# A change to a kernel

A Trainium2 kernel in raw Bass. Each change is traced through the code before it is run; then its result is given, and at the end why.

## The inputs

From the reference program:

~~~python
D_MODEL = 1024
BATCH = 1
SEQ = 2048
DEPTH = 2
HEAD_DIM = 64
SB_HEADS = 6
RET_HEADS = 6
MEM_HEADS = 4
MEM_TOKENS = 256
SB_WIDTH = SB_HEADS * HEAD_DIM
RET_WIDTH = RET_HEADS * HEAD_DIM
MEM_WIDTH = MEM_HEADS * HEAD_DIM
MIX_WIDTH = SB_WIDTH + RET_WIDTH + MEM_WIDTH
IN_WIDTH = 4 * SB_WIDTH + 4 * RET_WIDTH + 2 * MEM_WIDTH
Q_BLOCK = 128
RET_CHUNK = 128
ROPE_BASE = 10000.0
EPS = 1e-6
kernel_name = "hybrid_stickbreaking_retention_memory"
_drawn_inputs = setup_inputs
def setup_inputs(seed: int = 0) -> dict:
    key = jax.random.key(seed)
    ks = jax.random.split(key, 12)
    f32 = jnp.float32
    x = jax.random.normal(ks[0], (BATCH, SEQ, D_MODEL), f32)
    mem = jax.random.normal(ks[1], (BATCH, MEM_TOKENS, D_MODEL), f32)
    offsets = jax.random.randint(ks[2], (BATCH, 1), 0, 1024, dtype=jnp.int32)
    positions = (jnp.arange(SEQ, dtype=jnp.int32)[None, :] + offsets).astype(jnp.int32)
    norm_g = 1.0 + 0.02 * jax.random.normal(ks[3], (DEPTH, D_MODEL), f32)
    w_in = jax.random.normal(ks[4], (DEPTH, D_MODEL, IN_WIDTH), f32) * D_MODEL ** -0.5
    w_out = jax.random.normal(ks[5], (DEPTH, MIX_WIDTH, D_MODEL), f32) * MIX_WIDTH ** -0.5
    mem_norm_g = 1.0 + 0.02 * jax.random.normal(ks[6], (DEPTH, D_MODEL), f32)
    w_mem_kv = jax.random.normal(ks[7], (DEPTH, D_MODEL, 2 * MEM_WIDTH), f32) * D_MODEL ** -0.5
    mem_q_norm_g = 1.0 + 0.02 * jax.random.normal(ks[8], (DEPTH, HEAD_DIM), f32)
    mem_k_norm_g = 1.0 + 0.02 * jax.random.normal(ks[9], (DEPTH, HEAD_DIM), f32)
    ret_norm_g = 1.0 + 0.02 * jax.random.normal(ks[10], (DEPTH, RET_WIDTH), f32)
    return {"x": x, "mem": mem, "positions": positions, "norm_g": norm_g, "w_in": w_in,
            "w_out": w_out, "mem_norm_g": mem_norm_g, "w_mem_kv": w_mem_kv,
            "mem_q_norm_g": mem_q_norm_g, "mem_k_norm_g": mem_k_norm_g, "ret_norm_g": ret_norm_g}
def setup_inputs(seed=0):
    import zlib
    import numpy as np
    out = dict(_drawn_inputs(seed))
    spreads = {}
    factors = {'mem_norm_g': 8.0, 'mem_q_norm_g': 8.0, 'mem_k_norm_g': 8.0, 'ret_norm_g': 5.699}
    for name, (base, spread) in spreads.items():
        noise = np.random.default_rng([zlib.crc32(name.encode()), seed]).standard_normal(out[name].shape)
        drawn = base * np.exp(spread * noise) if base else spread * noise
        out[name] = __import__('jax').numpy.asarray(drawn.astype(out[name].dtype))
    for name, factor in factors.items():
        out[name] = (out[name] * factor).astype(out[name].dtype)
    return out
~~~

## The kernel

This version passes the check below. Parts that the changes do not touch are left out, as marked.

~~~python
from contextlib import ExitStack
import numpy as np
import concourse.bass as bass
from concourse import mybir
F32 = mybir.dt.float32
F32R = mybir.dt.float32r
BF16 = mybir.dt.bfloat16
I32 = mybir.dt.int32
ALU = mybir.AluOpType
ACT = mybir.ActivationFunctionType
AX = mybir.AxisListType
P = 128
D_MODEL = 1024
SEQ = 2048
DEPTH = 2
HD = 64
SB_HEADS, RET_HEADS, MEM_HEADS = 6, 6, 4
MEM_TOKENS = 256
IN_WIDTH = (4 * SB_HEADS + 4 * RET_HEADS + 2 * MEM_HEADS) * HD
# ... lines 20 to 22 left out
TILES = SEQ // P
SPAN = 512
SPANS = SEQ // SPAN
NBLK = IN_WIDTH // P
SBP, RETP, MEMP = SB_HEADS // 2, RET_HEADS // 2, MEM_HEADS // 2
# ... lines 28 to 31 left out
SBV = len(ORDER)
ORDER += range(_SB + 2 * SBP, _SB + 3 * SBP)
RETV = len(ORDER)
# ... lines 35 to 51 left out
def constants():
# ... lines 53 to 59 left out
    for h in range(RET_HEADS):
        c[:, C_DEC + h * P:C_DEC + (h + 1) * P] = np.where(gap >= 0, np.exp(lg[h] * np.maximum(gap, 0)), 0) * HD ** -0.5
        c[:, C_KD + h] = np.exp(lg[h] * (P - 1 - i)) * HD ** -0.5
        rows = slice((h % 2) * HD, (h % 2 + 1) * HD)
        c[rows, C_QD + h // 2 * P:C_QD + (h // 2 + 1) * P] = np.exp(lg[h] * (i + 1))[None, :]
        c[rows, C_CD + h // 2] = np.exp(lg[h] * P)
# ... lines 66 to 70 left out
def build(nc, x, mem, positions, norm_g, w_in, w_out, mem_norm_g, w_mem_kv, mem_q_norm_g, mem_k_norm_g,
          ret_norm_g, consts, out):
    proj = nc.dram_tensor("proj", (NBLK * P, SEQ), F32, kind="Internal").ap()
# ... lines 74 to 88 left out
class Phase:
# ... lines 90 to 99 left out
    def sem(self, name):
        s = self.stack.enter_context(self.nc.semaphore(f"{self.name}_{name}"))
        self.sems.append(s)
        return s
# ... lines 104 to 112 left out
def prologue(nc, cst, x_in, x_run, mem, positions, mem_norm_g, w_mem_kv, gq, gk, consts, rotary, mem_k, mem_v):
# ... lines 114 to 117 left out
    with Phase(nc, "pro") as ph:
# ... lines 119 to 140 left out
        cst_in, pos_in, mem_in, g_in, qk_in = (ph.sem(n) for n in ("cst_in", "pos_in", "mem_in", "g_in", "qk_in"))
        w_loaded = [ph.sem(f"w_loaded{l}") for l in range(DEPTH)]
        x_copied, stored = ph.sem("x_copied"), ph.sem("stored")
        table_ready, table_stored = ph.sem("table_ready"), ph.sem("table_stored")
        sq_ready, root_ready, turned, kv_ready, k_turned = (
            ph.sem(n) for n in ("sq_ready", "root_ready", "turned", "kv_ready", "k_turned"))
        dve, act = ph.sem("dve"), ph.sem("act")
        var_ready, rows_ready, cols_ready, kn_ready, out_ready, ang_ready = (
            ph.sem(n) for n in ("var_ready", "rows_ready", "cols_ready", "kn_ready", "out_ready", "ang_ready"))
# ... lines 150 to 175 left out
        def _(pool):
            pool.wait_ge(mem_in, 16)
            for i in range(4):
                rows = slice(i * SEQ // 4, (i + 1) * SEQ // 4)
                pool.dma_start(x_run[rows, :], x_in[rows, :]).then_inc(x_copied, 16)
# ... lines 181 to 295 left out
def project(nc, cst, layer, x_run, norm_g, w_in, rotary, proj, proj_lo):
    XR = 4
    PAIRS = NBLK // 2
    with Phase(nc, "prj") as ph:
# ... lines 300 to 306 left out
        var, y, t, lv = (ph.sb(n, [P, TILES]) for n in ("var", "y", "t", "lv"))
# ... lines 308 to 314 left out
        x_loaded = [ph.sem(f"x_loaded{i}") for i in range(XR)]
        w_loaded = [ph.sem(f"w_loaded{i}") for i in range(2)]
        g_loaded, table_loaded = ph.sem("g_loaded"), ph.sem("table_loaded")
        stored = [ph.sem(f"stored{c}") for c in range(SPANS)]
        lo_stored = [ph.sem(f"lo_stored{c}") for c in range(SPANS)]
        squared, var_ready, log_ready, root_ready, dve, x_scaled = (
            ph.sem(n) for n in ("squared", "var_ready", "log_ready", "root_ready", "dve", "x_scaled"))
        x_turned, hg_ready, hi_ready, lo_ready = (ph.sem(n) for n in ("x_turned", "hg_ready", "hi_ready", "lo_ready"))
        whi_ready, wlo_ready, acc_ready, evacuated, copied, sig_ready, rotated = (
            ph.sem(n) for n in ("whi_ready", "wlo_ready", "acc_ready", "evacuated", "copied", "sig_ready", "rotated"))
# ... lines 325 to 342 left out
        def _(sp):
# ... lines 344 to 349 left out
            def store(kind, n, c, at):
                if c == 0 and 2 <= n + 1 < NBLK:
                    load_w(n + 1)
                cols = slice(c * SPAN, (c + 1) * SPAN)
                if kind == "rotate":
                    sp.wait_ge(rotated, at - SPANS * RETQ + 1)
                else:
                    sp.wait_ge(evacuated, at + 1)
                sp.dma_start(proj[n * P:(n + 1) * P, cols], stage[:, c, :]).then_inc(stored[c], 16)
                if kind == "split":
                    sp.dma_start(proj_lo[n * P:(n + 1) * P, cols], extra[:, c, :]).then_inc(lo_stored[c], 16)
            sp.dma_start(g_c[:, :], norm_g[bass.ds(layer, 1)].rearrange("o (c p) -> (o p) c", p=P),
                         allow_slow_non_contiguous=True).then_inc(g_loaded, 16)
            for i in range(TILES):
# ... lines 364 to 368 left out
            sp.wait_ge(x_turned, TILES)
            for i in range(2):
                sp.dma_start(table[:, i, :], rotary[i * P:(i + 1) * P, :]).then_inc(table_loaded, 16)
            for kind, n0, n1 in KINDS:
                for pair in range(n0 // 2, n1 // 2):
                    for slot, c, at, _ in parts(pair):
                        store(kind, 2 * pair + slot, c, at)
# ... lines 376 to 379 left out
        def _(act):
            def w_split(pair, slot):
# ... lines 382 to 384 left out
                elif not (isinstance(pair, int) and pair == 0):
# ... lines 386 to 408 left out
            for i in range(TILES + 3):
                if i < TILES:
# ... lines 411 to 414 left out
                if 0 <= i - 1 < TILES:
# ... lines 416 to 420 left out
                if 0 <= i - 3 < TILES:
# ... lines 422 to 428 left out
        def _(pool):
            def w_split(pair, slot):
# ... lines 431 to 434 left out
                elif not (isinstance(pair, int) and pair == 0):
# ... lines 436 to 446 left out
            for j in range(TILES):
# ... lines 448 to 454 left out
        def _(v):
# ... lines 456 to 460 left out
            def evacuate(kind, n, c, at, a):
# ... lines 462 to 467 left out
                elif kind == "rotate":
                    cols = slice(c * SPAN, (c + 1) * SPAN)
# ... lines 470 to 473 left out
                    nc.vector.tensor_tensor(to, a[:, :], table[:, 0, cols], ALU.mult)
                    for q in range(4):
                        src, dst = slice((q ^ 1) * 32, (q ^ 1) * 32 + 32), slice(q * 32, q * 32 + 32)
                        ins = nc.vector.tensor_tensor(extra[dst, c, :], a[src, :], table[src, 1, cols], ALU.mult)
                    ins.then_inc(evacuated, 1)
                elif kind == "plain":
                    v.wait_ge(acc_ready, at + 1)
                    v.wait_ge(stored[c], n * 16)
                    nc.vector.tensor_copy(to, a[:, :]).then_inc(evacuated, 1)
                else:
                    v.wait_ge(sig_ready, (n - GATE0) * SPANS + c + 1)
                    nc.vector.tensor_tensor(to, a[:, :], to, ALU.mult).then_inc(evacuated, 1)
            def blocks(pair, kind, last):
                for slot, c, at, bank in parts(pair):
                    evacuate(kind, 2 * pair + slot, c, at, ps_a[bank])
            v.wait_ge(g_loaded, 16)
            for i in range(TILES + 2):
                if i < TILES:
                    v.wait_ge(squared, i + 1)
                    nc.vector.tensor_scalar(var[:, i:i + 1], var[:, i:i + 1], 1.0 / D_MODEL, EPS, ALU.mult, ALU.add).then_inc(var_ready, 1)
                if 0 <= i - 1 < TILES:
                    j = i - 1
                    v.wait_ge(root_ready, j + 1)
                    v.wait_ge(var_ready, j + 1)
                    s = slice(j, j + 1)
                    step(nc.vector.tensor_tensor(t[:, s], y[:, s], y[:, s], ALU.mult))
                    step(nc.vector.scalar_tensor_tensor(t[:, s], t[:, s], -0.5, var[:, s], ALU.mult, ALU.mult))
                    step(nc.vector.scalar_tensor_tensor(y[:, s], t[:, s], 1.5, y[:, s], ALU.add, ALU.mult))
                    nc.vector.tensor_scalar(x_t[:, j % XR, :], x_t[:, j % XR, :], y[:, s], None, ALU.mult).then_inc(x_scaled, 1)
                if 0 <= i - 2 < TILES:
                    j = i - 2
                    v.wait_ge(x_turned, j + 1)
                    if j >= 2:
                        v.wait_ge(lo_ready, j - 1)
                    nc.vector.tensor_tensor(hg[:, j % 2, :, :], ps_t[j % 2][:, :, :], wide(g_c[:, :], P), ALU.mult).then_inc(hg_ready, 1)
            by_pairs(v, blocks)
        @block.tensor
        def _(pe):
            def turn(j):
                pe.wait_ge(x_scaled, j + 1)
                if j >= 2:
                    pe.wait_ge(hg_ready, j - 1)
                for k in range(KC):
                    mm = nc.tensor.transpose(ps_t[j % 2][:, k, :], x_t[:, j % XR, k * P:(k + 1) * P], cst[:, C_ID:C_ID + P])
                mm.then_inc(x_turned, 1)
            def matmuls(slot, c, a):
                for k in range(KC):
                    for i, (w, h) in enumerate(((w_hi, h_hi), (w_hi, h_lo), (w_lo, h_hi))):
                        mm = nc.tensor.matmul(a[:, :], w[:, slot, k, :], h[:, k, c * SPAN:(c + 1) * SPAN],
                                              start=k == 0 and i == 0, stop=k == KC - 1 and i == 2)
                mm.then_inc(acc_ready, 1)
            TURNS = ((6, 7), (8, 9), (10, 11), (12, 13, 14, 15), (), (), (), ())
            for j in range(6):
                turn(j)
            pe.wait_ge(whi_ready, 2)
            pe.wait_ge(wlo_ready, 2)
            for slot, c, at, bank in parts(0):
                if slot == 0:
                    pe.wait_ge(hi_ready, 4 * c + 4)
                    pe.wait_ge(lo_ready, 4 * c + 4)
                if at >= SPANS:
                    pe.wait_ge(evacuated, at - SPANS + 1)
                matmuls(slot, c, ps_a[bank])
                for j in TURNS[at]:
                    turn(j)
            with pe.Fori(1, PAIRS) as pair:
                for slot in range(2):
                    pe.wait_ge(whi_ready, 2 * pair + slot + 1)
                    pe.wait_ge(wlo_ready, 2 * pair + slot + 1)
                    for c in range(SPANS):
                        pe.wait_ge(evacuated, (2 * pair + slot - 1) * SPANS + c + 1)
                        matmuls(slot, c, ps_a[c])
class Unit:
    def __init__(self, n, t, h, lo, width, first, last):
        self.n, self.t, self.h, self.lo, self.width, self.first, self.last = n, t, h, lo, width, first, last
        self.row = t * SB_HEADS + h
def units():
    found = []
    for t in range(TILES):
        count = -(-(t + 1) * P // SPAN)
        cuts = [(t + 1) * u // count * P for u in range(count + 1)]
        for h in range(SB_HEADS):
            for u in range(count - 1, -1, -1):
                found.append(Unit(len(found), t, h, cuts[u], cuts[u + 1] - cuts[u], u == count - 1, u == 0))
    return found
# ... lines 559 to 565 stand in the diff
        n = first[t + 1] - first[t]
        for k, what in enumerate(SIDE):
            if what:
                side.setdefault(first[t] + k * n // len(SIDE), []).append((what, t + 1 if what == "turn_v" else t))
    B, W3 = 4, 3
    SIG, SCAN, WEIGH, TURN, SPLIT, PV, FOLD = range(1, 8)
    STEPS = len(U) + FOLD
    def at(n, stage):
        return (n - stage,) if 0 <= n - stage < len(U) else ()
    with Phase(nc, "mix") as ph:
        k_st = ph.sb("k_st", [P, SB_HEADS, SEQ], F32R)
        v_st = ph.sb("v_st", [P, TILES, SB_HEADS, 2, HD], F32R)
        v_in = ph.sb("v_in", [P, 2, SBP, P])
        r_in = ph.sb("r_in", [P, 2, 3 * RETP, P])
        q_hi = ph.sb("q_hi", [P, 2, SB_HEADS, P], F32R)
        q_lo = ph.sb("q_lo", [P, 2, SB_HEADS, P], F32R)
        eye = ph.sb("eye", [P, P], BF16)
        mask = ph.sb("mask", [P, P], BF16)
        beta = ph.sb("beta", [P, B, SPAN])
        keep = ph.sb("keep", [P, B, SPAN])
        stick = ph.sb("stick", [P, B, SPAN + 1])
        zero = ph.sb("zero", [P, SPAN])
        w_t = ph.sb("w_t", [P, W3, SPAN])
        wt = ph.sb("wt", [P, W3, SPAN // P, 2, P], F32R)
        f1 = ph.sb("f1", [HD, 2, 2 * P])
        f2 = ph.sb("f2", [P, 2, 2 * P])
        o_t = ph.sb("o_t", [P, 2, MIXP, P])
        q_bd = ph.sb("q_bd", [P, 2, RETP, 2 * P])
        q_dec = ph.sb("q_dec", [P, RETP, P])
        k_hat = ph.sb("k_hat", [P, RETP * P])
        r_v = ph.sb("r_v", [P, RETP * P])
        sc = ph.sb("sc", [P, RET_HEADS, P])
        state = ph.sb("state", [P, RETP, P])
        ps_z = [ph.ps(f"ps_z{i}", [P, SPAN]) for i in range(2)]
        ps_w = [ph.ps(f"ps_w{i}", [P, SPAN]) for i in range(2)]
        ps_o = [ph.ps(f"ps_o{i}", [P, 512]) for i in range(2)]
        ps_1 = ph.ps("ps_1", [P, 512])
        ps_2 = ph.ps("ps_2", [P, 512])
        names = ("consts_ready z_ready sig_ready scanned seeded weighted w_turned wt_hi wt_lo pv_ready folded1 folded2 "
                 "folded zeroed qdec_ready "
                 "v_turned v_hi v_lo k_turned rv_turned khat_ready rv_ready scores1_ready scores2_ready sc_ready out_ready "
                 "ret_copied kv_ready "
                 "state_decayed state_ready").split()
        s = {n: ph.sem(n) for n in names}
        (consts_ready, z_ready, sig_ready, scanned, seeded, weighted, w_turned, wt_hi, wt_lo, pv_ready, folded1, folded2,
         folded, zeroed, qdec_ready,
# ... lines 612 to 622 stand in the diff
            his = proj[0:RETQ * P, :].rearrange("(h d) n -> d h n", d=HD)
            los = proj_lo.rearrange("(h d) n -> d h n", d=HD)
            values = proj[SBV * P:RETV * P, :].rearrange("(b p) n -> p b n", p=P)
            ret_qk = proj[RETQ * P:SBV * P, :].rearrange("(b p) n -> p b n", p=P)
# ... lines 627 to 664 stand in the diff
        def _(pe):
            def turn_v(t):
                if t >= TILES:
                    return
                pe.wait_ge(v_loaded[t % 2], 16 * (t // 2 + 1))
                if t == 1:
                    pe.wait_ge(v_lo, 1)
                if t >= 2:
                    pe.wait_ge(ret_copied, t - 1)
                for p in range(SBP):
                    mm = nc.tensor.transpose(ps_1[:, p * P:(p + 1) * P], v_in[:, t % 2, p, :], cst[:, C_ID:C_ID + P])
                mm.then_inc(v_turned, 1)
            def turn_k(t):
                pe.wait_ge(ret_loaded[t % 2], 16 * RET_DMAS * (t // 2 + 1))
                pe.wait_ge(v_lo, min(t + 2, TILES))
                pe.wait_ge(v_hi, min(t + 2, TILES))
                if t == TILES - 1:
                    pe.wait_ge(ret_copied, t)
                for p in range(RETP):
                    mm = nc.tensor.transpose(ps_1[:, p * P:(p + 1) * P], r_in[:, t % 2, RETP + p, :], cst[:, C_ID:C_ID + P])
                mm.then_inc(k_turned, 1)
            def turn_rv(t):
                if t >= 1:
                    pe.wait_ge(state_ready, t)
                for p in range(RETP):
                    mm = nc.tensor.transpose(ps_2[:, p * P:(p + 1) * P], r_in[:, t % 2, 2 * RETP + p, :], cst[:, C_ID:C_ID + P])
                mm.then_inc(rv_turned, 1)
            def scores1(t):
                pe.wait_ge(khat_ready, t + 1)
                for p in range(2):
                    mm = nc.tensor.matmul(ps_1[:, p * 2 * P:(p + 1) * 2 * P], r_in[:, t % 2, RETP + p, :], q_bd[:, t % 2, p, :],
                                          start=True, stop=True)
                mm.then_inc(scores1_ready, 1)
            def scores2(t):
                pe.wait_ge(rv_ready, t + 1)
                nc.tensor.matmul(ps_2[:, 0:2 * P], r_in[:, t % 2, RETP + 2, :], q_bd[:, t % 2, 2, :],
                                 start=True, stop=True).then_inc(scores2_ready, 1)
            def ret_out(p):
                def out(t):
                    pe.wait_ge(sc_ready, 2 * t + 2)
                    pe.wait_ge(qdec_ready, t + 1)
                    cols = slice(p * P, (p + 1) * P)
                    if t:
                        nc.tensor.matmul(ps_1[:, cols], state[:, p, :], q_dec[:, p, :], start=True, stop=False, skip_group_check=True)
                    for i in range(2):
                        rows = slice(i * HD, (i + 1) * HD)
                        mm = nc.tensor.matmul(ps_1[rows, cols], r_v[:, p * P + i * HD:p * P + (i + 1) * HD], sc[:, 2 * p + i, :],
                                              start=not t, stop=True, skip_group_check=True)
                    if p == RETP - 1:
                        mm.then_inc(out_ready, 1)
                return out
            def kv(t):
                for p in range(RETP):
                    cols = slice(p * P, (p + 1) * P)
                    mm = nc.tensor.matmul(ps_2[:, cols], k_hat[:, cols], r_v[:, cols], start=True, stop=True)
                mm.then_inc(kv_ready, 1)
            jobs = {"turn_v": turn_v, "turn_k": turn_k, "turn_rv": turn_rv, "scores1": scores1, "scores2": scores2,
                    "out0": ret_out(0), "out1": ret_out(1), "out2": ret_out(2), "kv": kv}
            pe.wait_ge(consts_ready, 4)
            turn_v(0)
            for n in range(STEPS):
                for m in at(n, TURN):
                    pe.wait_ge(weighted, m + 1)
                    if m >= 2:
                        pe.wait_ge(wt_lo, m - 1)
                    for b in range(U[m].width // P):
                        mm = nc.tensor.transpose(ps_w[m % 2][:, b * P:(b + 1) * P], w_t[:, m % W3, b * P:(b + 1) * P], cst[:, C_ID:C_ID + P])
                    mm.then_inc(w_turned, 1)
# ... lines 733 to 739 stand in the diff
                    nc.tensor.matmul(z, q_hi[:, u.t % 2, u.h, :], keys, start=True, stop=False)
                    mm = nc.tensor.matmul(z, q_lo[:, u.t % 2, u.h, :], keys, start=False, stop=not u.first)
                    if u.first:
                        mm = nc.tensor.matmul(ps_z[m % 2][:, u.width - P:u.width], eye[:, :], mask[:, :], start=False, stop=True)
                    mm.then_inc(z_ready, 1)
                for m in at(n, PV):
                    u = U[m]
                    pe.wait_ge(wt_lo, m + 1)
                    if u.first and u.h == 0:
                        pe.wait_ge(v_hi, u.t + 1)
                        pe.wait_ge(v_lo, u.t + 1)
                    if u.first and u.row >= 2:
                        pe.wait_ge(folded2, u.row - 1)
                    for b in range(u.width // P):
                        mm = nc.tensor.matmul(ps_o[u.row % 2][:, 0:2 * P],
                                              v_st[:, u.lo // P + b, u.h, :, :].rearrange("p a d -> p (a d)"),
                                              wt[:, m % W3, b, :, :].rearrange("p a q -> p (a q)"),
                                              start=u.first and b == 0, stop=u.last and b == u.width // P - 1)
                    mm.then_inc(pv_ready, 1)
                for what, t in side.get(n, ()):
                    jobs[what](t)
        @block.scalar
        def _(act):
            def turn_v(t):
                if t >= TILES:
                    return
                act.wait_ge(v_turned, t + 1)
                nc.scalar.copy(v_st[:, t, :, 0, :], ps_1[:, 0:SBP * P].rearrange("p (h d) -> p h d", d=HD)).then_inc(v_hi, 1)
            def copy_rv(t):
                act.wait_ge(rv_turned, t + 1)
                if t:
                    act.wait_ge(kv_ready, t)
                nc.scalar.copy(r_v[:, :], ps_2[:, 0:RETP * P]).then_inc(rv_ready, 1)
            def ret_out(t):
                act.wait_ge(out_ready, t + 1)
                if t >= 2:
                    act.wait_ge(o_stored[t % 2], 16 * (t // 2))
                nc.scalar.copy(o_t[:, t % 2, SBP:MIXP, :], ps_1[:, 0:RETP * P].rearrange("p (b n) -> p b n", n=P)).then_inc(ret_copied, 1)
            jobs = {"turn_v": turn_v, "turn_rv": copy_rv, "out2": ret_out}
            turn_v(0)
            for n in range(STEPS + 1):
                for m in at(n, SPLIT):
                    act.wait_ge(w_turned, m + 1)
                    if m >= W3:
                        act.wait_ge(pv_ready, m - W3 + 1)
                    blocks = U[m].width // P
                    nc.scalar.copy(wt[:, m % W3, 0:blocks, 0, :], ps_w[m % 2][:, 0:U[m].width].rearrange("p (b n) -> p b n", n=P)).then_inc(wt_hi, 1)
                for m in at(n, FOLD):
                    if U[m].last:
                        r = U[m].row
                        act.wait_ge(pv_ready, m + 1)
                        if r >= 2:
                            act.wait_ge(folded2, r - 1)
                        nc.scalar.copy(f1[:, r % 2, :], ps_o[r % 2][HD:P, 0:2 * P]).then_inc(folded1, 1)
                for m in at(n, SIG):
                    act.wait_ge(z_ready, m + 1)
                    if m >= B:
                        act.wait_ge(weighted, m - B + 1)
                        act.wait_ge(scanned, m - B + 1)
                    z = ps_z[m % 2][:, 0:U[m].width]
                    nc.scalar.activation(keep[:, m % B, 0:U[m].width], z, ACT.Sigmoid, scale=-HD ** -0.5)
                    nc.scalar.activation(beta[:, m % B, 0:U[m].width], z, ACT.Sigmoid, scale=HD ** -0.5).then_inc(sig_ready, 1)
                for what, t in side.get(n - 1, ()):
                    if what in jobs:
                        jobs[what](t)
        @block.vector
        def _(v):
            def turn_v(t):
                if t >= TILES:
                    return
                v.wait_ge(v_hi, t + 1)
                nc.vector.tensor_tensor(v_st[:, t, :, 1, :], ps_1[:, 0:SBP * P].rearrange("p (h d) -> p h d", d=HD),
                                        v_st[:, t, :, 0, :], ALU.subtract).then_inc(v_lo, 1)
            def decay_k(t):
                v.wait_ge(k_turned, t + 1)
                if t:
                    v.wait_ge(kv_ready, t)
                nc.vector.tensor_tensor(k_hat[:, :].rearrange("p (h d) -> p h d", d=HD),
                                        ps_1[:, 0:RETP * P].rearrange("p (h d) -> p h d", d=HD),
                                        wide(cst[:, C_KD:C_KD + RET_HEADS], HD), ALU.mult).then_inc(khat_ready, 1)
# ... lines 820 to 830 left out
            def add_state(t):
                v.wait_ge(kv_ready, t + 1)
                v.wait_ge(state_decayed, t + 1)
                for i in range(2):
                    rows, cols = slice(i * HD, (i + 1) * HD), slice(i * HD, (i + 1) * HD)
                    ins = nc.vector.tensor_tensor(state[rows, :, cols], ps_2[rows, 0:RETP * P].rearrange("p (b n) -> p b n", n=P)[:, :, cols],
                                                  state[rows, :, cols], ALU.add)
                ins.then_inc(state_ready, 1)
            jobs = {"turn_v": turn_v, "turn_k": decay_k, "scores1": decay_scores1, "scores2": decay_scores2, "kv": add_state}
# ... lines 840 to 844 left out
            turn_v(0)
            for n in range(STEPS + 1):
# ... lines 847 to 872 left out
                for m in at(n, FOLD):
                    if U[m].last:
# ... lines 875 to 879 left out
                        rows = slice((u.h % 2) * HD, (u.h % 2 + 1) * HD)
                        nc.vector.tensor_tensor(f2[rows, pair % 2, :], ps_o[r % 2][0:HD, 0:2 * P], f1[:, r % 2, :], ALU.add).then_inc(folded2, 1)
        @block.gpsimd
        def _(pool):
            def decay_q(t):
                pool.wait_ge(ret_loaded[t % 2], 16 * RET_DMAS * (t // 2 + 1))
# ... lines 886 to 894 left out
            jobs = {"turn_k": decay_q, "out2": decay_state}
# ... lines 896 to 916 left out
def emit(nc, cst, layer, proj, mixed, mem_k, mem_v, ret_norm_g, w_out, x_run):
    MT = MEM_TOKENS // P
    R, XR = 4, 3
    NR = RETP * P
    NVAR = NR + MEM_HEADS
    with Phase(nc, "emt") as ph:
# ... lines 923 to 951 left out
        s = {n: ph.sem(n) for n in names}
# ... lines 953 to 955 left out
        w_loaded = [ph.sem(f"w_loaded{c}") for c in range(ALLP)]
        loaded = [ph.sem(f"loaded{i}") for i in range(R)]
        x_loaded = [ph.sem(f"x_loaded{i}") for i in range(XR)]
        stored = [ph.sem(f"stored{i}") for i in range(XR)]
        DMAS = 3
        block = ph.block()
        STEPS = range(-2, TILES)
        W_STEPS = (range(ALLP // 2), range(ALLP // 2, ALLP))
        def here(t):
            return 0 <= t < TILES
        @block.sync
        def _(sp):
# ... lines 968 to 971 left out
            def load(t):
                at, cols = t % R, slice(t * P, (t + 1) * P)
                if t >= R:
                    sp.wait_ge(split_lo, t - R + 1)
                sp.dma_start(m[:, at, 0:MIXP, :], mix_v[:, :, cols]).then_inc(loaded[at], 16)
                sp.dma_start(m[:, at, MIXP:ALLP, :], mem_q[:, :, cols]).then_inc(loaded[at], 16)
                sp.dma_start(g[:, at, :, :], gates[:, :, cols]).then_inc(loaded[at], 16)
# ... lines 979 to 982 left out
            load(0)
# ... lines 984 to 987 left out
            for t in range(1, R):
# ... lines 989 to 991 left out
                load(t)
            load_x(0)
            for t in range(TILES + 1):
                if here(t + R):
                    load(t + R)
# ... lines 997 to 1001 left out
            for i in range(XR):
                sp.wait_ge(stored[i], 16 * len(range(i, TILES, XR)))
# ... lines 1004 to 1057 left out
        def _(v):
# ... lines 1059 to 1098 left out
            def add(t, half):
# ... lines 1100 to 1102 left out
                cols = slice(half * 512, (half + 1) * 512)
                nc.vector.tensor_tensor(x_t[:, t % XR, cols], ps_y[2 * (t % 2) + half][:, :], x_t[:, t % XR, cols], ALU.add).then_inc(added, 1)
# ... lines 1105 to 1107 left out
            for i in range(2):
                rows = slice(i * HD, (i + 1) * HD)
                nc.vector.tensor_copy(kb_raw[rows, :, i, :], k_raw[rows, :, :]).then_inc(kb_ready, 1)
# ... lines 1111 to 1133 left out
            add(TILES - 1, 1)
# ... lines 1135 to 1159 left out
        def _(pe):
# ... lines 1161 to 1186 left out
            def attend(t):
# ... lines 1188 to 1190 left out
                for h in range(MEM_HEADS):
                    rows = slice((h % 2) * HD, (h % 2 + 1) * HD)
                    for b in range(MT):
                        mm = nc.tensor.matmul(ps_att[rows, (h // 2) * P:(h // 2 + 1) * P], m_v[:, b, h * HD:(h + 1) * HD],
                                              prob_t[:, h, b, :], start=b == 0, stop=b == MT - 1)
                mm.then_inc(attended, 1)
            def project_part(t, part):
# ... lines 1198 to 1203 left out
                cols = slice(half * 512, (half + 1) * 512)
                for c in range(quarter * ALLP // 2, (quarter + 1) * ALLP // 2):
                    if t == 0 and part < 2:
                        pe.wait_ge(wlo_ready, c + 1)
                    for i, (a, w) in enumerate(((m_hi, wo_hi), (m_hi, wo_lo), (m_lo, wo_hi))):
                        mm = nc.tensor.matmul(ps_y[2 * (t % 2) + half][:, :], a[:, t % 2, c, :], w[:, c, cols],
# ... lines 1210 to 1246 left out
~~~

## The check

Each version is built for the chip and then run in the instruction-level simulator with its race detector on. The run must end, and the outputs must be finite and agree with the reference within bounds. A version can fail by a data race, a semaphore race, a deadlock, NaN or inf, wrong values, a read of memory that it has not written, or a refusal by the build. The simulator fills memory that was never written with NaN and refuses most reads of bytes that still belong to an earlier tile.

## Change 1, to the kernel above

~~~diff
--- before.py
+++ after.py
@@ -559,7 +559,7 @@
 def mix(nc, cst, proj, proj_lo, mixed):
     U = units()
     first = [next(u.n for u in U if u.t == t) for t in range(TILES)] + [len(U)]
-    SIDE = ("turn_v", "", "", "", "turn_k", "turn_rv", "", "", "", "scores1", "scores2", "", "", "", "out0", "", "out1", "",
+    SIDE = ("", "turn_v", "", "", "turn_k", "turn_rv", "", "", "", "scores1", "scores2", "", "", "", "out0", "", "out1", "",
             "out2", "", "kv", "", "", "")
     side = {}
     for t in range(TILES):
@@ -612,11 +612,12 @@
          v_turned, v_hi, v_lo, k_turned, rv_turned, khat_ready, rv_ready, scores1_ready, scores2_ready, sc_ready, out_ready,
          ret_copied, kv_ready,
          state_decayed, state_ready) = (s[n] for n in names)
-        sb_loaded = [ph.sem(f"sb_loaded{i}") for i in range(2)]
+        k_loaded = [ph.sem(f"k_loaded{i}") for i in range(2)]
+        q_loaded = [ph.sem(f"q_loaded{i}") for i in range(2)]
         ret_loaded = [ph.sem(f"ret_loaded{i}") for i in range(2)]
         o_stored = [ph.sem(f"o_stored{i}") for i in range(2)]
         v_loaded = [ph.sem(f"v_loaded{i}") for i in range(2)]
-        SB_DMAS, RET_DMAS = 6, 4
+        K_DMAS, Q_DMAS, RET_DMAS = 2, 4, 4
         block = ph.block()
         @block.sync
         def _(sp):
@@ -627,38 +628,53 @@
             ret_q = proj[RETQ * P:(RETQ + RETP) * P, :].rearrange("(b i d) n -> i d b n", i=2, d=HD)
             ret_v = proj[RETV * P:MEMQ * P, :].rearrange("(b p) n -> p b n", p=P)
             to = mixed.rearrange("(b p) n -> p b n", p=P)
-            def load(t):
+            def load_v(t):
+                if t >= 2:
+                    sp.wait_ge(v_turned, t - 1)
+                sp.dma_start(v_in[:, t % 2, :, :], values[:, :, t * P:(t + 1) * P]).then_inc(v_loaded[t % 2], 16)
+            def load_k(t):
                 at, cols = t % 2, slice(t * P, (t + 1) * P)
                 for half, of in enumerate((his, los)):
                     rows = slice(half * HD, (half + 1) * HD)
-                    sp.dma_start(k_st[rows, :, cols].bitcast(F32), of[:, SB_HEADS:2 * SB_HEADS, cols]).then_inc(sb_loaded[at], 16)
+                    sp.dma_start(k_st[rows, :, cols].bitcast(F32), of[:, SB_HEADS:2 * SB_HEADS, cols]).then_inc(k_loaded[at], 16)
+            def load_q(t):
+                at, cols = t % 2, slice(t * P, (t + 1) * P)
                 if t >= 2:
                     sp.wait_ge(z_ready, first[t - 1])
                 for q, of in ((q_hi, his), (q_lo, los)):
                     for half in range(2):
                         rows = slice(half * HD, (half + 1) * HD)
-                        sp.dma_start(q[rows, at, :, :].bitcast(F32), of[:, 0:SB_HEADS, cols]).then_inc(sb_loaded[at], 16)
-                if t >= 2:
-                    sp.wait_ge(v_turned, t - 1)
-                sp.dma_start(v_in[:, at, :, :], values[:, :, cols]).then_inc(v_loaded[at], 16)
+                        sp.dma_start(q[rows, at, :, :].bitcast(F32), of[:, 0:SB_HEADS, cols]).then_inc(q_loaded[at], 16)
+            def load_ret(t):
+                at, cols = t % 2, slice(t * P, (t + 1) * P)
                 if t >= 2:
                     sp.wait_ge(scores2_ready, t - 1)
                     sp.wait_ge(qdec_ready, t - 1)
-                else:
+                elif t == 0:
                     sp.wait_ge(zeroed, 1)
                 for i in range(2):
                     rows, at_cols = slice(i * HD, (i + 1) * HD), slice(i * P, (i + 1) * P)
                     sp.dma_start(q_bd[rows, at, :, at_cols], ret_q[i, :, :, cols]).then_inc(ret_loaded[at], 16)
                 sp.dma_start(r_in[:, at, 0:2 * RETP, :], ret_qk[:, :, cols]).then_inc(ret_loaded[at], 16)
                 sp.dma_start(r_in[:, at, 2 * RETP:3 * RETP, :], ret_v[:, :, cols]).then_inc(ret_loaded[at], 16)
-            load(0)
-            load(1)
-            for t in range(TILES):
-                if t + 2 < TILES:
-                    load(t + 2)
+            def store(t):
                 sp.wait_ge(folded, SBP * (t + 1))
                 sp.wait_ge(ret_copied, t + 1)
                 sp.dma_start(to[:, :, t * P:(t + 1) * P], o_t[:, t % 2, :, :]).then_inc(o_stored[t % 2], 16)
+            for t in range(2):
+                load_v(t)
+                load_k(t)
+                load_q(t)
+                load_ret(t)
+            for t in range(TILES + 1):
+                if t + 2 < TILES:
+                    load_v(t + 2)
+                    load_ret(t + 2)
+                    load_k(t + 2)
+                if t:
+                    store(t - 1)
+                if t + 2 < TILES:
+                    load_q(t + 2)
             for i in range(2):
                 sp.wait_ge(o_stored[i], 16 * TILES // 2)
         @block.tensor
@@ -733,7 +749,8 @@
                 for m in at(n, 0):
                     u = U[m]
                     if m == first[u.t]:
-                        pe.wait_ge(sb_loaded[u.t % 2], 16 * SB_DMAS * (u.t // 2 + 1))
+                        pe.wait_ge(k_loaded[u.t % 2], 16 * K_DMAS * (u.t // 2 + 1))
+                        pe.wait_ge(q_loaded[u.t % 2], 16 * Q_DMAS * (u.t // 2 + 1))
                     if m >= 2:
                         pe.wait_ge(sig_ready, m - 1)
                     z, keys = ps_z[m % 2][:, 0:u.width], k_st[:, u.h, u.lo:u.lo + u.width]
~~~

### Trace

1. The hunks, in order.
 - SIDE: `turn_v` moves from index 0 to index 1; the list still has 24 entries. It touches ps_1, v_turned, v_hi, v_lo.
 - Semaphores: `sb_loaded` (2) becomes `k_loaded` (2) and `q_loaded` (2); 6 DMAs become 2 and 4.
 - SP: `load` splits into `load_v`, `load_k`, `load_q`, `load_ret`; the `zeroed` wait stays for t == 0 only; a `store` function appears.
 - SP loop: 17 trips, with v, ret and k of t+2, then store(t-1), then q of t+2.
 - PE: one wait at `m == first[u.t]` becomes two.

2. SIDE placement. The step is `first[t] + k * n // 24`, with n = 6, 12, 18 or 24 units for tiles 0-3, 4-7, 8-11, 12-15. For k = 1 this gives 0, 0, 0 and 1. So only tiles 12-15 move, by one step. In those tiles turn_k sits at step 4, so the gap is 3. Tiles 0-3 have turn_v at 0 and turn_k at 1, a smaller gap.

3. Is ps_1 free at the new place? turn_v(13) now runs at first[12]+1. PE waits `ret_copied, t - 1` = 12, meaning that out2(11) was copied by the scalar engine. The next writer, turn_k(12), waits v_lo >= 14 and v_hi >= 14, so both readers of turn_v(13) are done. In tile 15 turn_v(16) returns at once, and turn_k(15) waits min(17, 16) = 16 and ret_copied 15. The scalar engine takes turn_v from `side.get(n - 1)`, one step later, between old neighbours. The vector loop's side lines are left out; it takes the same dictionary, and the gap it must absorb is larger than the tile 0 gap. The first PV of tile 13 waits v_hi 14, whose turn is 23 steps earlier. Closed.

4. Counts of the new semaphores. load_k issues 2 DMAs on k_loaded[t%2], 32 per tile. PE waits 16*2*(t//2+1): tile 0 takes 32, tile 2 takes 64, tile 15 takes 256; eight tiles per slot give 8*32 = 256. load_q issues 4, 64 per tile; tile 15 waits 512 and gets 8*64 = 512. Equal.

5. Can a later tile's increment fill an earlier wait? The Trainium skill's DMA page warns that two DMAs sharing one semaphore can satisfy a wait before the first has landed. For k_loaded[0] the danger is load_k(2) in flight before PE has passed >= 32 for tile 0. load_k(2) now follows load_ret(2), which waits `scores2_ready, t - 1` = 1. scores2(0) stands in PE's stream after tile 0's wait at m = 0, so that wait has passed. Middle: load_k(9) follows scores2_ready >= 8, so scores2(7) is done and tile 7's wait is past. For q_loaded, load_q(2) waits z_ready >= first[1] = 6, after PE's tile 0 wait. load_v(t) waits v_turned >= t-1, meaning turn_v(t-2) passed its v_loaded wait. load_ret(t) waits scores2_ready and qdec_ready t-1, so both consumers of ret_loaded, PE's turn_k and the pool's decay_q, are past the earlier value. Within one tile every wait asks for the full total.

6. Buffer reuse. q_hi and q_lo slot t%2 are rewritten after z_ready >= first[t-1], when every score matmul of tile t-2 has completed. v_in is rewritten after turn_v(t-2) completed. r_in and q_bd are read by turn_k, turn_rv, scores1, scores2 and the pool; the skill's TensorE page says that matmuls complete in program order, so scores2(t-2) covers the PE readers, and qdec_ready covers decay_q. load_k(t+2) writes columns (t+2)*128 onward of k_st. Units of tile t or t+1 end at (t+1)*128 or (t+2)*128, so the writes are disjoint. No k_st column is written twice.

7. Does load_ret(1) need its own zeroed wait? q_bd's zero blocks must be written first. The former code waited for the same value 1 for both t = 0 and t = 1. SP meets it in load_ret(0), and load_ret(1) is issued later by SP, so the order is inherited. The DMAs ahead of that wait (v, k, q of tile 0) touch none of q_bd.

8. Does the k/q split leave a read uncovered? Keys of tile t come from column blocks 0..t. PE waits for block t at first[t] and waited for earlier blocks at earlier tiles. Queries of slot t%2 have the q_loaded wait. The printed lines hold no other user of `sb_loaded`; parts of the vector and pool bodies are left out.

9. Cycle hunt, first trips. Trip 0: load_v(2) needs v_turned 1, from turn_v(0) before the loop. load_ret(2) needs scores2(0) and decay_q(0), fed by load_ret(0). load_k(2), then load_q(2) at z_ready 6. Trip 1: load_v(3) needs turn_v(1), in tile 0. load_ret(3) needs scores2(1), in tile 1, whose k and q came from the initial loads. Then store(0) needs folded 3 and ret_copied 1. Unit 5's FOLD step is 12, and tile 2's first z is also at step 12, with q(2) issued in trip 0. load_q(3) is wanted at step 18, later than that.

10. Is store now too late? store(t-1) used to precede load(t+1)'s successor; now it also waits for scores2(t). Its waiting consumer is ret_out(t+1) on the scalar engine, o_stored[(t+1)%2] >= 16*((t+1)//2), and the fold writes of tile t+1 into o_t. For t = 1: ret_out(2) asks for 16 from store(0), behind scores2(1). scores2(1) needs rv_ready and khat work of tile 1, which never needs o_t of tile 2. The same holds for t = 8: ret_out(9) needs store(7), behind scores2(8), one tile earlier in PE order. The pool's qdec(t) is a job of tile t, ahead of its folds for tile t+1. The printed scalar stream shows no wait in tile t on store(t-1): ret_out(t) wants store(t-2), issued in trip t-1. No cycle closes.

11. Middle trip t = 7: load_v(9) wants v_turned 8 (turn_v(7), tile 6), load_ret(9) wants scores2(7), store(6) wants folded 21 and ret_copied 7, load_q(9) wants z_ready first[8]. Tile 8 needs k and q issued in trip 6, the q behind store(5) and z_ready first[7]; all lie before tile 8.

12. Last trips. t = 13 loads tile 15 and stores 12. t = 14, 15 and 16 issue store(13), store(14), store(15). That makes 16 stores, 8 per slot, 128 each, and the final wait is 16*16//2 = 128. Nothing is lost.

13. Resources. Two semaphores are added to 38 in this phase, small against the 256 on the core, of which some are reserved. No tensor, shape or engine changed; the DMA access patterns are the former ones, still on SP.

14. Weighing. The riskiest new access is load_k(t+2) on a semaphore of its own; load_ret's scores2_ready wait ahead of it orders it behind PE's wait. The next is the later store, closed by the one-tile slack at ret_out. What remains is the unseen pool and vector lines. The forecast is that the version passes.

Verdict before the run: it passes the check (chance of passing: 91 in 100).

### Result

The version passed the check.

## Why change 1 passed

A near version failed with a semaphore race:

~~~text
SemaphoreRace: SP (I-2658) increments semaphore 187:mix_sb_loaded0 from 96 to 112 and is not ordered after PE (I-2924)'s wait for it >= 96, which can be met by SP (I-2634) (incremented it to 16), SP (I-2635) (incremented it to 32), SP (I-2636) (incremented it to 48), SP (I-2637) (incremented it to 64), SP (I-2638) (incremented it to 80), SP (I-2639) (incremented it to 96) and also by SP (I-2635) (incremented it to 32), SP (I-2636) (incremented it to 48), SP (I-2637) (incremented it to 64), SP (I-2638) (incremented it to 80), SP (I-2639) (incremented it to 96) and this update: on hardware the wait may pass after either.
~~~

From that version to this one:

~~~diff
--- before.py
+++ after.py
@@ -613,9 +613,10 @@
          ret_copied, kv_ready,
          state_decayed, state_ready) = (s[n] for n in names)
-        sb_loaded = [ph.sem(f"sb_loaded{i}") for i in range(2)]
+        k_loaded = [ph.sem(f"k_loaded{i}") for i in range(2)]
+        q_loaded = [ph.sem(f"q_loaded{i}") for i in range(2)]
         ret_loaded = [ph.sem(f"ret_loaded{i}") for i in range(2)]
         o_stored = [ph.sem(f"o_stored{i}") for i in range(2)]
         v_loaded = [ph.sem(f"v_loaded{i}") for i in range(2)]
-        SB_DMAS, RET_DMAS = 6, 4
+        K_DMAS, Q_DMAS, RET_DMAS = 2, 4, 4
         block = ph.block()
         @block.sync
@@ -636,5 +637,5 @@
                 for half, of in enumerate((his, los)):
                     rows = slice(half * HD, (half + 1) * HD)
-                    sp.dma_start(k_st[rows, :, cols].bitcast(F32), of[:, SB_HEADS:2 * SB_HEADS, cols]).then_inc(sb_loaded[at], 16)
+                    sp.dma_start(k_st[rows, :, cols].bitcast(F32), of[:, SB_HEADS:2 * SB_HEADS, cols]).then_inc(k_loaded[at], 16)
             def load_q(t):
                 at, cols = t % 2, slice(t * P, (t + 1) * P)
@@ -644,5 +645,5 @@
                     for half in range(2):
                         rows = slice(half * HD, (half + 1) * HD)
-                        sp.dma_start(q[rows, at, :, :].bitcast(F32), of[:, 0:SB_HEADS, cols]).then_inc(sb_loaded[at], 16)
+                        sp.dma_start(q[rows, at, :, :].bitcast(F32), of[:, 0:SB_HEADS, cols]).then_inc(q_loaded[at], 16)
             def load_ret(t):
                 at, cols = t % 2, slice(t * P, (t + 1) * P)
@@ -669,6 +670,6 @@
                 if t + 2 < TILES:
                     load_v(t + 2)
+                    load_ret(t + 2)
                     load_k(t + 2)
-                    load_ret(t + 2)
                 if t:
                     store(t - 1)
@@ -749,5 +750,6 @@
                     u = U[m]
                     if m == first[u.t]:
-                        pe.wait_ge(sb_loaded[u.t % 2], 16 * SB_DMAS * (u.t // 2 + 1))
+                        pe.wait_ge(k_loaded[u.t % 2], 16 * K_DMAS * (u.t // 2 + 1))
+                        pe.wait_ge(q_loaded[u.t % 2], 16 * Q_DMAS * (u.t // 2 + 1))
                     if m >= 2:
                         pe.wait_ge(sig_ready, m - 1)
~~~

The weak place is the key load of tile t+2, which runs ahead on a semaphore that PE still waits on for tile t. In the near version SP issued `load_v(t + 2)`, then `load_k(t + 2)`. For tile 2 the only wait in front was `v_turned` >= 1, met by `turn_v(0)`, which PE runs before its first key wait. The message shows it: SP (I-2658) takes `mix_sb_loaded0` from 96 to 112, unordered after PE's wait for 96.

In this version `load_ret(t + 2)` comes first. For t = 0 it waits `scores2_ready` >= 1, and `scores2(0)` follows PE's tile 0 waits. So `k_loaded[0]` moves past 32 only after that wait has passed. `q_loaded[0]` is held by `sp.wait_ge(z_ready, first[t - 1])`, with value 6.

The deciding rule, from the message and the DMA skill page, is that a later DMA's increments must not be able to fill an earlier wait. By the code the order is what cures it: split semaphores with the old order would leave `k_loaded[0]` open at 32 to 48 (not run).

The earlier passing kernel also issued keys for tile 2 with no wait printed in `load` before them. What protected them is not settled here.

On a chip. No chip run of this version is shown, and a pass in the simulator leaves that open.

The trace in hindsight. The forecast was right. Step 5 decided it: `load_k(2)` follows `load_ret(2)`, whose `scores2_ready` wait lies behind PE's tile 0 wait.

Step 3 is false in one number: "whose turn is 23 steps earlier". The turn is at first[12]+1 and the first PV of tile 13 at first[13]+6, which is first[12]+30, so the distance is 29. The closing stands.

Steps 3, 8 and 10 leaned in part on left-out vector and pool lines. The pass settles for the simulator that no cycle arises through the later store and that no left-out line misses the renamed semaphore.

To carry over. When a combined load is split and part of it is moved ahead, check for each semaphore which wait orders the next tile's first increment after the consumer's wait for the current tile, or after the increments that this wait counts. A wait met by work that the consumer does before its own wait does not order the increment after that wait.
